# A change to a kernel

A Trainium2 kernel in Tile. Each change is traced through the code before it is run; then its result is given, and at the end why.

## The inputs

From the reference program:

~~~python
D_MODEL = 1024
BATCH = 1
SEQ = 256
DEPTH = 2
N_MIXERS = 2
N_A_LAYERS = (DEPTH + N_MIXERS - 1) // N_MIXERS
N_B_LAYERS = DEPTH // N_MIXERS
D_FF = 4 * D_MODEL
RMS_EPS = 1e-6
ROPE_THETA = 10000.0
N_MOD = 6
D_RNN = 1280
LRU_BLOCKS = 5
LRU_BLOCK = D_RNN // LRU_BLOCKS
CONV_WIDTH = 4
LRU_C = 8.0
N_HEADS = 16
HEAD_DIM = D_MODEL // N_HEADS
KV_DIM = HEAD_DIM
IDX_HEADS = 8
IDX_DIM = 64
TOPK_MAX = 256
Q_BLOCK = 128
B_WIDTHS = (N_HEADS * HEAD_DIM, KV_DIM, KV_DIM, IDX_HEADS * IDX_DIM, IDX_DIM, IDX_HEADS)
B_IN = sum(B_WIDTHS)
B_SPLITS = tuple(int(v) for v in np.cumsum(B_WIDTHS)[:-1])
GRID_W = 64
NA_HEADS = 8
NA_HEAD_DIM = 64
NA_WIN_ROWS = 8
NA_WIN_COLS = 16
NA_WIDTH = NA_HEADS * NA_HEAD_DIM
MLA_HEADS = 8
MLA_Q_RANK = 384
MLA_KV_RANK = 256
MLA_NOPE_DIM = 64
MLA_ROPE_DIM = 32
MLA_V_DIM = 64
MLA_WIDTH = MLA_HEADS * MLA_V_DIM
ROPE_BASE = 10000.0
N_EXPERTS = 16
EC_CAPACITY = 2
EXPERT_FF = 1024
PLE_DIM = 256
IN_COLS = sum(IN_SPLITS)
def setup_inputs(seed=0):
    out = dict(first_inputs(seed))
    for name, value in second_inputs(seed + 1).items():
        if name != "x":
            out[name + "_2"] = value
    return out
def setup_inputs(seed=0):
    import zlib
    import numpy as np
    out = dict(_drawn_inputs(seed))
    spreads = {}
    factors = {'norm_mix_g': 2.783,
     'norm_ffn_g': 2.921,
     'a_conv_b': 3.345,
     'a_gate_r_b': 8.0,
     'a_gate_i_b': 7.833,
     'b_q_norm_g': 8.0,
     'b_k_norm_g': 8.0,
     'norm_mix_2': 7.951,
     'na_rpb_2': 8.0,
     'mla_q_norm_2': 8.0,
     'mla_kv_norm_2': 8.0,
     'norm_moe_2': 7.766,
     'norm_ple_2': 8.0,
     'norm_final_2': 5.653}
    for name, (base, spread) in spreads.items():
        noise = np.random.default_rng([zlib.crc32(name.encode()), seed]).standard_normal(out[name].shape)
        drawn = base * np.exp(spread * noise) if base else spread * noise
        out[name] = __import__('jax').numpy.asarray(drawn.astype(out[name].dtype))
    for name, factor in factors.items():
        out[name] = (out[name] * factor).astype(out[name].dtype)
    return out
~~~

## The kernel

This version passes the check below. Parts that the changes do not touch are left out, as marked.

~~~python
from contextlib import ExitStack
import numpy as np
import concourse.bass as bass
import concourse.tile as tile
from concourse import mybir
from concourse._compat import with_exitstack
F32 = mybir.dt.float32
F32R = mybir.dt.float32r
AF = mybir.ActivationFunctionType
ALU = mybir.AluOpType
AX = mybir.AxisListType
PSUM = bass.MemoryType.PSUM
D = 1024
T = 256
NT = 2
NK = 8
# ... lines 17 to 22 left out
LOOK = 3
# ... lines 24 to 32 left out
NCOLS = _at
# ... lines 34 to 39 left out
NCONST = _at
NKEPT = CONST["dsa_c"][0]
def _constants():
# ... lines 43 to 57 left out
    rows, cols = np.floor(tok / 64), np.mod(tok, 64)
# ... lines 59 to 68 left out
def _layout(inp):
# ... lines 70 to 72 left out
    cols = np.empty((128, NCOLS), np.float32)
# ... lines 74 to 122 left out
    o["w_router"] = a["w_router_2"].reshape(2, NK, 128, 16).transpose(0, 2, 1, 3).reshape(2, 128, 128)
    return {k: np.ascontiguousarray(v) for k, v in o.items()}
class Stream:
# ... lines 126 to 133 left out
    def pump(self):
        while self.free and self.at < len(self.plan):
            key, parts = self.plan[self.at]
            slot = self.free.pop(0)
            for view, src in parts:
                DMAK[self.nc.sync.dma_start(out=view(slot), in_=src).ins.name] = key
            self.where[key] = slot
            self.at += 1
    def get(self, key):
        return self.where[key]
    def done(self, key):
        slot = self.where.pop(key)
        if any(slot is b for b in self.back):
            self.back = [b for b in self.back if b is not slot]
        elif self.want and any(slot is b for b in self.own):
            self.want -= 1
            self.held.append(slot)
        else:
            self.free.append(slot)
        self.pump()
# ... lines 154 to 167 left out
def rows(src, k0, k):
    return src[k0 * 128:(k0 + k) * 128, :].rearrange("(k p) n -> p k n", p=128)
@with_exitstack
def body(ctx: ExitStack, tc, A, out, dbg=None):
    nc = tc.nc
    ve, sc, gp, pe = nc.vector, nc.scalar, nc.gpsimd, nc.tensor
    ctx.enter_context(tc.manual_schedule())
    fix = ctx.enter_context(tc.tile_pool(name="fix", bufs=1))
# ... lines 176 to 178 left out
    bankA = [psp.tile([128, 512], F32, name=f"psA{i}") for i in range(4)]
    bankW = [psp.tile([128, 512], F32, name=f"psW{i}") for i in range(4)]
    xt = fix.tile([128, NK, T], F32, name="xt")
    class Parts:
        def __init__(self, halves, part):
            self.halves, self.part = halves, part
        def __getitem__(self, at):
            p, c, t = at
            first, n = (c.start, c.stop - c.start) if isinstance(c, slice) else (c, 1)
            o = 4 * self.part + first % 4
            assert o + n <= 4 * self.part + 4
            return self.halves[first // 4][p, slice(o, o + n) if isinstance(c, slice) else o, t]
    def tiles(name, dt, which=None):
        n, shape = {"act": (2, [128, NK, T + 2]), "act2": (2, [128, 8, T]), "spl": (LOOK + 1, [128, 2, SLOT // 2])}[name]
# ... lines 193 to 201 left out
    modc = fix.tile([128, 2, 48], F32, name="modc")
    condR = early[:, NCONST - NKEPT:NCONST - NKEPT + 256].rearrange("p (k n) -> p k n", n=32)
# ... lines 204 to 216 left out
        def matmul(self, *a, **k):
            r = _mm(*a, **k)
            counted["n"] = r.ins.name
            return r
        def transpose(self, *a, **k):
            r = _tr(*a, **k)
            counted["n"] = r.ins.name
            return r
    pe = PEC()
    MARKS.clear()
    def mark(nm):
        MARKS.append((nm, counted["n"]))
    def tmp():
        return tmpp.tile([128, 512], F32, name="tmp")
# ... lines 231 to 233 left out
    def psA():
        b = bankA.pop(0)
        bankA.append(b)
        return b
    def psW():
        b = bankW.pop(0)
        bankW.append(b)
        return b
# ... lines 242 to 247 left out
    def VC(name, i=0, n=None):
        o, w = COLS[name]
        return col[:, o + i:o + (w if n is None else i + n)]
    ident = C("ident")
    plan = []
    def load(key, *parts):
        plan.append((key, parts))
    def load_cols(key, src, c0, n):
        load(key, (V3(NK, n), src[:, c0:c0 + n].rearrange("(k p) n -> p k n", p=128)))
    def load_rows(key, src, k0, k):
        load(key, (V3(k, src.shape[1]), rows(src, k0, k)))
    ADA = ((0, 1), (3, 4), (2, 5))
    def load_ada_k(l, g, k):
        w = A["ada_w"][l][128 * k:128 * k + 128, :]
        a, b = ADA[g]
        load(("ada", l, g, k), (lambda s: s.rearrange("p (v n) -> p v n", v=2),
                                w.rearrange("p (v n) -> p v n", n=1024)[:, a:b + 1:b - a, :]))
    def load_ada(l, g):
        for k in range(NK):
            load_ada_k(l, g, k)
    def load_k512(key, src, c0):
        for i in range(2):
            load(key + (i,), (V3(4, 512), src[512 * i:512 * i + 512, c0:c0 + 512].rearrange("(k p) n -> p k n", p=128)))
    def load_ffn(l, side=lambda j: None):
        for j in range(16):
# ... lines 273 to 282 stand in the diff
            lru.append(("out", 0))
    lru += [("ri", 4), ("out", 1), ("out", 2), ("ada", 2), ("out", 3), ("out", 4)]
    nada = 0
    for what, n, *half in lru:
        if what == "in":
            load_cols(("ain", n, half[0]), A["a_w_in"][n], 256 * half[0], 256)
        elif what == "ri":
# ... lines 290 to 295 stand in the diff
                nada += 1
    def ada_beside(j):
        if 1 <= j < 9:
            load_ada_k(1, 1, j - 1)
        if 7 <= j < 15:
            load_ada_k(1, 0, j - 7)
    load_ffn(0, ada_beside)
    for k in range(4):
        load_ada_k(1, 2, k)
    load_k512(("bin", 1), A["b_w_in"], 200)
    load_cols(("bin", 0), A["b_w_in"], 0, 200)
    for i in range(2):
        load_k512(("bin", 2 + i), A["b_w_in"], 200 + 512 * (1 + i))
    for k in range(4, 8):
        load_ada_k(1, 2, k)
    for i in range(4):
        load_rows(("bout", i), A["b_w_out"], 2 * i, 2)
    load_ffn(1)
    for l in range(2):
        w = A["w_in_2"][l]
# ... lines 316 to 322 left out
        for i, n in enumerate((512, 256)):
            load(("wq", l, i), (V3(3, n), A["mla_wq_up_2"][l][:, 512 * i:512 * i + n].rearrange("(k p) n -> p k n", p=128)))
        load_rows(("wkv", l), A["mla_wkv_up_2"][l], 0, 2)
        for i in range(8):
            load_cols(("gate", l, i), w, 2208 + 256 * i, 256)
        for nm in ("na", "mla"):
            for i in range(2):
                load((nm + "o", l, i), (V3(4, 512), A[f"w_{nm}_o_2"][l][:, 512 * i:512 * i + 512]
                                        .rearrange("(k p) n -> p k n", p=128)))
        for i in range(4):
            load_rows(("wout", l, i), A["w_out_2"][l], 2 * i, 2)
        for e in range(16):
            if e == 12:
                load_rows(("plew", l), A["ple_w_2"][l], 0, 2)
            for nm in ("1", "3", "2"):
                for i in range(4):
                    load_rows(("moe" + nm, l, e, i), A[f"moe_w{nm}_2"][l, e], 2 * i, 2)
        for i in range(4):
            load_rows(("pleg", l, i), A["ple_gate_w_2"][l], 2 * i, 2)
    sc.dma_start(out=col, in_=A["cols"])
    sc.dma_start(out=con, in_=A["consts"][:, 0:NKEPT])
    gp.dma_start(out=xt, in_=A["xT"])
    gp.dma_start(out=early[:, 0:NCONST - NKEPT], in_=A["consts"][:, NKEPT:NCONST])
    st = Stream(nc, ring, plan)
    pieces = []
    def piece(key, view, last):
        pieces.append((key, view, last))
    def piece_cols(key, f, n, last, w=128):
        piece(key, lambda s: V3(NK, n)(s)[:, :, f * 128:f * 128 + w], last)
# ... lines 352 to 373 left out
    for what, n, *half in lru:
        if what == "in":
            pieces_cols(("ain", n, half[0]))
        elif what == "ri":
            pieces_gates(n)
        elif what == "out":
# ... lines 380 to 382 left out
    for i in range(4):
        piece(("bin", 0), lambda s, i=i: V3(NK, 200)(s)[:, 2 * i:2 * i + 2, :], i == 3)
# ... lines 385 to 419 left out
    def split_next():
        i = pos["split"]
        key, view, last = pieces[i]
        src = view(st.get(key))
        k, n = src.shape[1], src.shape[2]
        buf = spl.pop(0)
        spl.append(buf)
        h, lw = (buf[:, i, 0:k * n].rearrange("p (k n) -> p k n", n=n) for i in range(2))
        sc.activation(out=h, in_=src, func=AF.Copy)
        ve.tensor_tensor(out=lw, in0=src, in1=h.bitcast(F32), op=ALU.subtract)
        if last:
            st.done(key)
# ... lines 432 to 434 left out
    def use_piece(key, lag=0, pin=False):
        i = pos["use"]
        assert pieces[i][0] == key, (pieces[i][0], key)
        while pos["split"] <= i:
            split_next()
        while pos["split"] < len(pieces) and pos["split"] < i + len(spl) - lag and pieces[pos["split"]][0] in st.where:
            if any(i < b <= pos["split"] for b in barriers):
                break
            split_next()
        pos["use"] += 1
        buf = buf_of.pop(i)
        if pin:
            spl[:] = [b for b in spl if b is not buf]
            pinned.append(buf)
        return ready.pop(i)
# ... lines 450 to 452 left out
    def look_ahead(n=LOOK + 1):
        i = pos["use"]
        while pos["split"] < len(pieces) and pos["split"] < i + n and pieces[pos["split"]][0] in st.where:
            split_next()
    def mm3(ps, s_hi, s_lo, m_hi, m_lo, first, last):
        pe.matmul(ps, s_hi, m_hi, start=first, stop=False)
        pe.matmul(ps, s_lo, m_hi, start=False, stop=False)
        pe.matmul(ps, s_hi, m_lo, start=False, stop=last)
    def ws(ps, key, rhs, c0=0, pc=None):
        wh, wl = pc if pc is not None else use_piece(key)
        k, w = wh.shape[1], ps.shape[-1]
        for i in range(k):
            sl = slice(c0, c0 + 128)
            mm3(ps, wh[:, i, sl], wl[:, i, sl], rhs[0][:, i, 0:w], rhs[1][:, i, 0:w], i == 0, i == k - 1)
    def wm(banks, key, lhs, k0, ktot, kl=None, pc=None):
        wh, wl = use_piece(key) if pc is None else pc
        kk, ncol = wh.shape[1], wh.shape[2]
        kl = k0 if kl is None else kl
        for i in range(kk):
            k = k0 + i
            for tt in range(NT):
                xh = lhs[0][:, kl + i, tt * 128:tt * 128 + 128]
                xl = lhs[1][:, kl + i, tt * 128:tt * 128 + 128]
                for n, b in enumerate(banks[tt]):
                    w = min(512, ncol - 512 * n)
                    mm3(b[:, 0:w], xh, xl, wh[:, i, 512 * n:512 * n + w], wl[:, i, 512 * n:512 * n + w],
                        k == 0, k == ktot - 1)
    def ws_multi(outs, keys, rhs, behind):
        pcs = [use_piece(k, i) for i, k in enumerate(keys)]
        w = outs[0].shape[-1]
        for i in range(NK):
            for ps, (wh, wl) in zip(outs, pcs):
                mm3(ps, wh[:, i, 0:128], wl[:, i, 0:128], rhs[0][:, i, 0:w], rhs[1][:, i, 0:w], i == 0, i == NK - 1)
            behind(i)
    def open_group(ps):
        pe.matmul(ps, zero[:, 0:128], zero[:, 0:ps.shape[-1]], start=True, stop=False)
    def open_banks(banks):
        for b in banks:
            open_group(b)
    def chunk(banks, c):
        return banks[c // 2][:, T * (c % 2):T * (c % 2) + T]
    def wrow(banks, pc, c, m, last):
        wh, wl = pc
        mm3(chunk(banks, c), wh[:, 0, 128 * c:128 * c + 128], wl[:, 0, 128 * c:128 * c + 128], m[0], m[1],
            False, last and c % 2 == 1)
    def wrows(banks, key, m):
        pc = use_piece(key)
        for c in range(NK):
# ... lines 501 to 510 left out
    def last_rows(banks, keys, ms, stages, beside=None):
        pcs = [use_piece(k, i) for i, k in enumerate(keys)]
        def mm(p):
            for c in (2 * p, 2 * p + 1):
                for i, pc in enumerate(pcs):
                    wrow(banks, pc, c, ms[i], i == len(pcs) - 1)
# ... lines 517 to 519 left out
        ve.tensor_scalar(out=v, in0=ss, scalar1=1.0 / n, scalar2=EPS, op0=ALU.mult, op1=ALU.add)
# ... lines 521 to 530 left out
    def square_only(p):
        nst[p] = t = tmp()
        sc.activation(out=t, in_=flatc(pair(xt, p)), func=AF.Square)
# ... lines 534 to 539 left out
    def stat(p):
        if p == 2:
            nst["ps"] = psA() if nst.get("in_a") else psW()
# ... lines 543 to 550 left out
        ve.tensor_scalar(out=v, in0=nst["ps"][:, 0:2], scalar1=1.0 / D, scalar2=EPS, op0=ALU.mult, op1=ALU.add)
        gp.tensor_tensor(out=rr, in0=v, in1=mhalf[:, 0:2], op=ALU.pow)
    def row_of_r():
        ps = nst["ps"]
        for tt in range(NT):
            pe.matmul(ps[:, 128 + 128 * tt:256 + 128 * tt], rr[:, tt:tt + 1].broadcast_to([128, 128]), ident,
                      start=True, stop=True)
        sc.activation(out=rb, in_=ps[:, 128:384], func=AF.Copy)
    def hi_of(dst, a):
        def f(p):
            for c in (2 * p, 2 * p + 1):
                sc.activation(out=dst[0][:, c, 0:T], in_=xt[:, c, :], func=AF.Copy, scale=a[:, c:c + 1])
        return f
    def lo_of(dst, a):
        def f(p):
            for c in (2 * p, 2 * p + 1):
                ve.scalar_tensor_tensor(out=dst[1][:, c, 0:T], in0=xt[:, c, :], scalar=a[:, c:c + 1],
                                        in1=dst[0][:, c, 0:T].bitcast(F32), op0=ALU.mult, op1=ALU.subtract)
        return f
    def raw(add, dst, a):
        hi, lo = hi_of(dst, a), lo_of(dst, a)
# ... lines 572 to 582 left out
            row_of_r()
    def shift_col(dst, b):
        h, lw = (d[:, :, T:T + 2] for d in dst)
        b2 = b.unsqueeze(2).broadcast_to([128, NK, 2])
        sc.activation(out=h, in_=b2, func=AF.Copy)
        ve.tensor_tensor(out=lw, in0=b2, in1=h.bitcast(F32), op=ALU.subtract)
    low = misc[:, 0:2048]
# ... lines 590 to 597 stand in the diff
                c = 2 * p + u
                sc.activation(out=dst[0][:, c, 0:T], in_=z[:, c, :], func=AF.Identity, scale=a[:, c:c + 1], bias=b[:, c:c + 1])
                ve.tensor_scalar(out=t[:, T * u:T * u + T], in0=z[:, c, :], scalar1=a[:, c:c + 1], scalar2=b[:, c:c + 1],
                                 op0=ALU.mult, op1=ALU.add)
            ve.tensor_tensor(out=pair(dst[1], p), in0=t.rearrange("p (c t) -> p c t", t=T),
                             in1=pair(dst[0], p).bitcast(F32), op=ALU.subtract)
    def add_g(banks, g):
# ... lines 605 to 609 left out
    def split_to(hi, lo, ps, a=None):
        if a is None:
            sc.activation(out=hi, in_=ps, func=AF.Copy)
            ve.tensor_tensor(out=lo, in0=ps, in1=hi.bitcast(F32), op=ALU.subtract)
            return
        sc.activation(out=hi, in_=ps, func=AF.Copy, scale=a)
        ve.scalar_tensor_tensor(out=lo, in0=ps, scalar=a, in1=hi.bitcast(F32), op0=ALU.mult, op1=ALU.subtract)
    def transpose_to(dst, c0, src, nch):
        for c2 in range(nch // 2):
            ps = psW()
            for c in range(2):
                for tt in range(NT):
                    o = c * 256 + tt * 128
                    pe.transpose(ps[:, o:o + 128], src[:, tt, (2 * c2 + c) * 128:(2 * c2 + c) * 128 + 128], ident)
            k = c0 + 2 * c2
            split_to(dst[0][:, k:k + 2, :].rearrange("p k t -> p (k t)"),
                     dst[1][:, k:k + 2, :].rearrange("p k t -> p (k t)"), ps)
# ... lines 627 to 629 left out
    cond = VC("cond")
    sig = small(8)
    sc.activation(out=sig, in_=cond, func=AF.Sigmoid)
    ve.tensor_tensor(out=cond, in0=cond, in1=sig, op=ALU.mult)
    ve.tensor_copy(condR, cond.unsqueeze(2).broadcast_to([128, NK, 32]))
# ... lines 635 to 638 left out
    def ada_k(ps, l, g, k):
        w = st.get(("ada", l, g, k))
        for q in range(4):
            pe.matmul(ps[32 * q:32 * q + 32, :], condR[:, k, :], w[:, 512 * q:512 * q + 512],
                      start=k == 0, stop=k == NK - 1, tile_position=(0, 32 * q))
        st.done(("ada", l, g, k))
# ... lines 645 to 647 left out
    def ada_bias(l, g, cols):
        ve.tensor_tensor(out=mod_cols(modc[:, l, :], l, g), in0=cols, in1=mod_cols(VC("ada_b", 48 * l, 48), l, g),
                         op=ALU.add)
    def ada_fin(l, g, ps):
        t = tmp()
        sc.activation(out=t, in_=ps, func=AF.Copy)
        pt = psW()
# ... lines 655 to 665 stand in the diff
        c = cond[:, k:k + 1]
        if k == 0:
            ve.tensor_scalar(out=acc[:, sl], in0=w[:, sl], scalar1=c, scalar2=None, op0=ALU.mult)
        else:
            ve.scalar_tensor_tensor(out=acc[:, sl], in0=w[:, sl], scalar=c, in1=acc[:, sl], op0=ALU.mult, op1=ALU.add)
        if half:
            st.done(("ada", l, g, k))
    def ada_sum(acc, l, g):
        ps = psW()
        for j in range(16):
            pe.matmul(ps[:, j:j + 1], acc[:, 128 * j:128 * j + 128], sml[:, 4:5], start=True, stop=True)
        ada_bias(l, g, ps[:, 0:16].rearrange("p (v q j) -> p v q j", q=2, j=4))
    def modv(l, v):
        return modc[:, l, 8 * v:8 * v + 8]
    def gain_cols(l, v, g):
        a = sml[:, 416 + 8 * (v // 2):424 + 8 * (v // 2)]
        ve.scalar_tensor_tensor(out=a, in0=modv(l, v), scalar=1.0, in1=g, op0=ALU.add, op1=ALU.mult)
        return a
    def ffn(l, side, stages):
        first = [psW(), psW()]
        ws_multi([p[:, 0:T + 2] for p in first], [("f1", l, 0)] * 2, act, raw_behind)
        banks = [psA() for _ in range(4)]
        open_banks(banks)
        for n in range(32):
            if n < 2:
                ps = first[n]
            else:
                ps = psW()
                ws(ps[:, 0:T + 2], ("f1", l, n // 2), act)
            t = tmp()
# ... lines 696 to 708 left out
        last_rows(banks, [("f2", l, 15)] * 2, [[a[:, c, :] for a in act2] for c in (6, 7)],
                  stages(add_g(banks, modv(l, 5))), {4: lambda: look_ahead(3)})
    def second(l):
        s0, s1, s2, s3, s4 = st.take(5)
        if l == 0:
            st.give([low, early])
        na_z = misc[:, 2048:5120].rearrange("p (h e) -> p h e", h=8)
        gp.dma_start(out=misc[:, 2048:5120], in_=A["na_z"][l])
        wr = wrt[:, l, :].rearrange("p (k e) -> p k e", e=16)
        gm = VC("norm_moe_2", 8 * l, 8)
# ... lines 719 to 746 left out
        def na_s(h):
# ... lines 748 to 752 left out
            t = tmp()
            for tt in range(NT):
                sl = slice(256 * tt, 256 * tt + 256)
# ... lines 756 to 759 left out
            for tt in range(NT):
                sl = slice(256 * tt, 256 * tt + 256)
# ... lines 762 to 764 left out
        def ml_s(h):
# ... lines 766 to 769 left out
            t = tmp()
            ve.tensor_reduce(out=mx[:, h, :], in_=ps.rearrange("p (t s) -> p t s", t=NT), axis=AX.X, op=ALU.max)
            ve.tensor_scalar(out=mx[:, h, :], in0=mx[:, h, :], scalar1=-(96.0 ** -0.5), scalar2=None, op0=ALU.mult)
            for tt in range(NT):
                sl = slice(256 * tt, 256 * tt + 256)
# ... lines 775 to 777 left out
        def att_t(h):
            t = prob.pop(h)
            ps = psW()
            for kc in range(2):
                for tt in range(NT):
                    pe.transpose(ps[:, kc * 256 + tt * 128:kc * 256 + tt * 128 + 128],
                                 t[:, tt * 256 + kc * 128:tt * 256 + kc * 128 + 128], ident)
            pt = tmp()
            if h % 2:
                ve.tensor_copy(pt, ps)
            else:
                sc.activation(out=pt, in_=ps, func=AF.Copy)
            prob[h, "t"] = pt
        def att_pv(h, val):
            pt = prob.pop((h, "t"))
            if h == 0:
                prob["o"] = [psA(), psA()]
            for tt in range(NT):
                for kc in range(2):
                    pe.matmul(prob["o"][tt][:, 64 * h:64 * h + 64], pt[:, kc * 256 + tt * 128:kc * 256 + tt * 128 + 128],
# ... lines 798 to 805 left out
        va = [[psA()], [psA()]]
# ... lines 807 to 809 left out
        def v_evac():
            for tt in range(NT):
                sc.activation(out=na_v[:, tt, :], in_=va[tt][0], func=AF.Copy, scale=rr[:, tt:tt + 1])
        ssq = {}
        def f_lat(j):
            ps = psW()
            ws(ps[:, 0:256], ("lat", l, j // 2), act)
            g = VC("mla_q_norm_2", 3 * l + j, 1) if j < 3 else VC("mla_kv_norm_2", 2 * l + j - 3, 1)
# ... lines 818 to 904 left out
        def f_gate(i):
            dst = ga if i < 8 else gb
# ... lines 907 to 917 left out
        def f_out(nm, f):
            src, g = (oa, ga) if nm == "nao" else (ob, gb)
# ... lines 920 to 936 left out
        ps = [psW(), psW()]
        pcs = [use_piece(("naqk", l, k, 0), k, True) for k in range(2)]
# ... lines 939 to 1038 left out
        banks = [psA() for _ in range(4)]
# ... lines 1040 to 1068 left out
        ve.tensor_reduce(out=nm_, in_=psv, axis=AX.X, op=ALU.max)
        ve.scalar_tensor_tensor(out=nm_, in0=nm_, scalar=-1.0, in1=rr, op0=ALU.mult, op1=ALU.mult)
# ... lines 1071 to 1074 left out
        ve.tensor_tensor(out=aff, in0=lg, in1=rs.unsqueeze(2).broadcast_to([128, NT, 16]), op=ALU.mult)
        ps = psW()
# ... lines 1077 to 1090 left out
        src = ps[0:16, 0:256]
        for _ in range(4):
            ve.max(out=mx8[0:16], in_=src)
            ve.match_replace(out=af_t, in_to_replace=mx8[0:16], in_values=src, imm_value=-1.0)
            src = af_t
        ve.tensor_scalar(out=mk, in0=af_t, scalar1=-0.5, scalar2=None, op0=ALU.is_lt)
        w1_ = tmp()
        cum, sl_ = w1_[0:16, 0:256], w1_[0:16, 256:512]
        ve.tensor_tensor_scan(out=cum, data0=ones_row[0:16, :], data1=mk, initial=0.0, op0=ALU.mult, op1=ALU.add)
        ve.tensor_tensor(out=sl_, in0=cum, in1=mk, op=ALU.mult)
        ps = psW()
# ... lines 1102 to 1137 left out
        for e in range(16):
# ... lines 1139 to 1141 left out
            for j, nm in enumerate(("1", "3")):
                for i in range(4):
                    key = ("moe" + nm, l, e, i)
                    w = V3(2, 1024)(st.get(key))
                    for k in range(2):
                        for q in range(4):
                            pe.matmul(ph[32 * q:32 * q + 32, 256 * j:256 * j + 256], xg[:, 2 * i + k, 32 * el:32 * el + 32],
                                      w[:, k, 256 * q:256 * q + 256], start=(i == 0 and k == 0), stop=(i == 3 and k == 1),
                                      tile_position=(0, 32 * q))
                    st.done(key)
                    if e + j == 0 and i == 1:
                        gather(0, [1])
                if j == 0:
                    hs = tmp()
# ... lines 1156 to 1162 left out
            for j in range(2):
                pe.transpose(ps[:, 128 * j:128 * j + 128], hs[:, 256 + 128 * j:384 + 128 * j], ident)
            ht = tmp()
            sc.activation(out=ht[:, 0:256], in_=ps[:, 0:256], func=AF.Copy)
            po = psW()
            for i in range(4):
                key = ("moe2", l, e, i)
                w = V3(2, 1024)(st.get(key))
                for k in range(2):
                    kk = 2 * i + k
                    lh = ht[:, 128 * (kk % 2) + 32 * (kk // 2):128 * (kk % 2) + 32 * (kk // 2) + 32]
                    for q in range(4):
                        pe.matmul(po[32 * q:32 * q + 32, 0:256], lh, w[:, k, 256 * q:256 * q + 256],
                                  start=kk == 0, stop=kk == 7, tile_position=(0, 32 * q))
                st.done(key)
            for q in range(4):
                if q % 2:
                    ve.tensor_copy(o4[32 * el:32 * el + 32, 256 * q:256 * q + 256], po[32 * q:32 * q + 32, 0:256])
                else:
                    sc.activation(out=o4[32 * el:32 * el + 32, 256 * q:256 * q + 256], in_=po[32 * q:32 * q + 32, 0:256],
                                  func=AF.Copy)
            if e == 12:
                st.hold(2)
            if e == 13:
                st.reclaim(extra + [low] * l)
            if e == 14 and l == 0:
                st.hold(3)
            if el == 3:
                if g == 0:
                    banks = [psA() for _ in range(4)]
                    open_banks(banks)
# ... lines 1194 to 1196 left out
                if e == 15:
                    act[:], act2[:], spl[:] = tiles("act", F32R), tiles("act2", F32R), tiles("spl", F32R)
                    gple = VC("norm_ple_2", 8 * l, 8)
                    lo = lo_of(act, gple)
                    look_ahead(1)
                    def ple_in(p):
                        for c in (2 * p, 2 * p + 1):
                            sc.activation(out=act[0][:, c, 0:T], in_=chunk(banks, c), func=AF.Copy, scale=gple[:, c:c + 1])
                        ve.tensor_copy(flatc(pair(xt, p)), banks[p])
                        lo(p)
                        look_ahead(min(p + 2, 4))
# ... lines 1208 to 1211 left out
            if e == 12:
                t = tmp()
                rms = small(2)
                ve.reciprocal(rms, rr)
                for tt in range(NT):
                    sl = slice(128 * tt, 128 * tt + 128)
                    ve.tensor_scalar(out=t[:, sl], in0=ident, scalar1=rms[:, tt:tt + 1], scalar2=None, op0=ALU.mult)
                for c in range(NK):
                    for tt in range(NT):
                        sl = slice(128 * tt, 128 * tt + 128)
                        pe.matmul(chunk(banks, c)[:, sl], xn[:, tt, 128 * c:128 * c + 128], t[:, sl], start=False, stop=False)
            if e == 13:
                hold = st.take(2)
                pw = hold[0][:, 0:2048].rearrange("p (c t) -> p c t", t=T)
                pT = hold[1][:, 0:512].rearrange("p (k t) -> p k t", t=T)
                gp.dma_start(out=pT, in_=A["pT"][l].rearrange("(k p) t -> p k t", p=128))
                w = V3(2, 1024)(st.get(("plew", l)))
                for p in range(4):
# ... lines 1230 to 1235 left out
                    sc.activation(out=flatc(pair(pw, p)), in_=ps, func=AF.Copy, scale=0.5)
                st.done(("plew", l))
        dump(5 + 3 * l)
        mark('ple')
        banks = [psW() for _ in range(4)]
        nst["in_a"] = True
        open_banks(banks)
# ... lines 1243 to 1247 left out
        def ple_a(p):
            gt[p] = t = tmp()
# ... lines 1250 to 1257 left out
        if l == 0:
            last_rows(banks, [("pleg", l, 3)] * 2, ms_, [ple_a] + raw(ple_b, act, VC("norm_mix_2", 8, 8)), {4: lambda: look_ahead(3)})
        else:
            nf = VC("norm_final")
            po = [[psA(), psA()], [psA(), psA()]]
# ... lines 1263 to 1268 left out
            def fin_c(p):
                if p >= 2:
                    stat(p)
                for c in (2 * p, 2 * p + 1):
                    for tt in range(NT):
                        pe.transpose(po[tt][c // 4][:, 128 * (c % 4):128 * (c % 4) + 128],
                                     fx[:, c, 128 * tt:128 * tt + 128], ident)
# ... lines 1276 to 1279 left out
            for n in range(2):
                for tt in range(NT):
# ... lines 1282 to 1284 left out
                    else:
                        sc.activation(out=o_, in_=po[tt][n], func=AF.Copy, scale=r)
                    nc.sync.dma_start(out=out[tt * 128:tt * 128 + 128, 512 * n:512 * n + 512], in_=o_)
        nst["in_a"] = False
        if l == 0:
            st.held += hold
        else:
            st.give(hold)
        dump(6 + 3 * l)
# ... lines 1294 to 1316 stand in the diff
    c2 = sml[:, 448:458]
    bri = sml[:, 96:116]
    ta_, tb_, tc_ = sml[:, 48:58], sml[:, 64:74], sml[:, 80:90]
    ve.tensor_scalar(out=ta_, in0=lam, scalar1=-1.0, scalar2=None, op0=ALU.mult)
    ve.tensor_tensor(out=tb_, in0=ta_, in1=lam, op=ALU.min)
    sc.activation(out=tb_, in_=tb_, func=AF.Exp)
    ve.tensor_scalar(out=tc_, in0=tb_, scalar1=2.0, scalar2=None, op0=ALU.add)
    ve.reciprocal(tc_, tc_)
    ve.tensor_tensor(out=tb_, in0=tb_, in1=tc_, op=ALU.mult)
    ve.tensor_tensor(out=tc_, in0=tb_, in1=tb_, op=ALU.mult)
    ve.tensor_scalar(out=c8, in0=tc_, scalar1=1.0 / 15, scalar2=1.0 / 13, op0=ALU.mult, op1=ALU.add)
    for d in (11, 9, 7, 5, 3, 1):
        ve.tensor_tensor(out=c8, in0=c8, in1=tc_, op=ALU.mult)
        ve.tensor_scalar(out=c8, in0=c8, scalar1=1.0 / d, scalar2=None, op0=ALU.add)
    ve.tensor_tensor(out=c8, in0=c8, in1=tb_, op=ALU.mult)
    ve.tensor_scalar(out=c8, in0=c8, scalar1=2.0, scalar2=None, op0=ALU.mult)
    ve.tensor_scalar(out=ta_, in0=ta_, scalar1=0.0, scalar2=None, op0=ALU.max)
    ve.tensor_tensor(out=c8, in0=c8, in1=ta_, op=ALU.add)
    ve.tensor_scalar(out=nc4, in0=c8, scalar1=-4.0, scalar2=None, op0=ALU.mult)
    ve.tensor_scalar(out=c2, in0=c8, scalar1=2.0, scalar2=None, op0=ALU.mult)
    ve.tensor_scalar(out=bri, in0=col[:, COLS["br"][0]:COLS["br"][0] + 20], scalar1=0.5, scalar2=None, op0=ALU.mult)
    held = st.take(4)
    class Chunks:
        def __init__(self, at, where):
            self.at, self.where = at, where
        def __call__(self, c, n=1):
            i = self.at + c
            s = self.where[i // 8]
            return s[:, (i % 8) * T:(i % 8 + n) * T].rearrange("p (c t) -> p c t", t=T)
    bx = Chunks(0, [misc[:, 0:2048], misc[:, 2048:3072]])
    bg, br_, bi_ = Chunks(0, held), Chunks(10, held), Chunks(20, held)
    xbp = [misc[:, 4096 + 520 * i:4616 + 520 * i].rearrange("p (c t) -> p c t", t=T + 4) for i in range(2)]
# ... lines 1349 to 1356 stand in the diff
        return x.rearrange("p c t -> p (c t)")
    def lru_g1(n):
# ... lines 1359 to 1365 stand in the diff
    def lru_g2(n):
        z = zt[n]
        gbf = flat(bg(2 * n, 2))
        sc.activation(out=z, in_=z, func=AF.Tanh, scale=float(np.sqrt(2.0 / np.pi)))
        ve.scalar_tensor_tensor(out=gbf, in0=z, scalar=1.0, in1=gbf, op0=ALU.add, op1=ALU.mult)
    def lru_ri(n, g):
        pc = use_piece(("ag", n))
        ps = psW()
        for f in range(2):
            ws(ps[:, f * 256:f * 256 + 256], None, hT2[n % 2], c0=f * 128, pc=pc)
        dst = br_ if g == 0 else bi_
        for f in range(2):
            c = 2 * n + f
            sc.activation(out=dst(c)[:, 0, :], in_=ps[:, f * 256:f * 256 + 256], func=AF.Tanh, scale=0.5,
# ... lines 1380 to 1394 left out
        sc.activation(out=r_, in_=r_, func=AF.Sqrt)
        ve.scalar_tensor_tensor(out=r_, in0=a_, scalar=1.0, in1=r_, op0=ALU.add, op1=ALU.mult)
        ve.tensor_tensor(out=u_, in0=u_, in1=r_, op=ALU.mult)
# ... lines 1398 to 1403 left out
        ve.tensor_tensor(out=g_, in0=g_, in1=r_, op=ALU.mult)
    def lru_y(n):
        y = hT2[2 + n % 2]
        sc.activation(out=y[0], in_=bg(2 * n, 2), func=AF.Copy, scale=0.25)
        ve.scalar_tensor_tensor(out=flat(y[1]), in0=flat(bg(2 * n, 2)), scalar=0.25, in1=flat(y[0]).bitcast(F32),
                                op0=ALU.mult, op1=ALU.subtract)
    def lru_in(n, half, f):
        if f == 0:
            pss[half] = psW()
        ws(pss[half][:, f * 256:f * 256 + 256], ("ain", n, half), act)
# ... lines 1414 to 1420 stand in the diff
        xb = xbp[n % 2]
        for f in range(2):
            c = 2 * n + f
            o = bx(c)[:, 0, :]
            ve.tensor_scalar(out=o, in0=xb[:, f, 1:1 + T], scalar1=VC("conv_w", c, 1), scalar2=VC("conv_b", c, 1),
                             op0=ALU.mult, op1=ALU.add)
            for j in range(1, 4):
                ve.scalar_tensor_tensor(out=o, in0=xb[:, f, 1 + j:1 + j + T], scalar=VC("conv_w", 10 * j + c, 1),
                                        in1=o, op0=ALU.mult, op1=ALU.add)
    def lru_xc(n):
        h = hT2[n % 2]
        sc.activation(out=h[0], in_=bx(2 * n, 2), func=AF.Copy)
        ve.tensor_tensor(out=h[1], in0=bx(2 * n, 2), in1=h[0].bitcast(F32), op=ALU.subtract)
    zbuf = [held[3][:, 1536:2048], misc[:, 2560:3072]]
    zt = {}
    ab = keep_bank()
    nada = 0
    def lru_ada(n):
        nonlocal nada
        for _ in range(n):
            ada_k(ab, 0, 1 + nada // 8, nada % 8)
            nada += 1
            if nada % 8 == 0:
                ada_fin(0, nada // 8, ab)
    def lru_out(n):
        for i in range(2):
            wrows(banks, ("aout", n), [a[:, i, :] for a in hT2[2 + n % 2]])
    for n in range(5):
        if n:
# ... lines 1450 to 1476 stand in the diff
    lru_a(3)
    lru_b(3)
    for g in range(2):
        lru_ri(4, g)
    lru_scan(3)
    lru_g2(4)
    lru_out(1)
# ... lines 1484 to 1489 left out
    bankW.append(ab)
    lru_out(3)
    lru_y(4)
    fA = gain_cols(0, 4, VC("norm_ffn_g", 0, 8))
    shift_col(act, modv(0, 3))
    last_rows(banks, [("aout", 4)] * 2, [[a[:, c, :] for a in hT2[2]] for c in range(2)],
              raw(add_g(banks, modv(0, 2)), act, fA))
    st.give(held)
# ... lines 1498 to 1501 left out
    def ada_side(n):
# ... lines 1503 to 1508 left out
        if n == 16:
            ab1.append(keep_bank())
        if n >= 16 and n % 2 == 0:
            ada_k(ab1[0], 1, 0, (n - 16) // 2)
        if n == 24:
            st.hold(3)
        if n == 30:
            ada_fin(1, 0, ab1[0])
            bankW.append(ab1[0])
# ... lines 1518 to 1534 left out
    cq, sq, ck, sk = [take_cols(misc, at, NT, 64) for _ in range(4)]
    wv, m8 = take_cols(misc, at, NT, 8), take_cols(misc, at, NT, 8)
    rq, rsum, tmx = [take_cols(misc, at, NT, 16) for _ in range(3)]
    vq = take_cols(misc, at, NT, 8)
    kvr, kv2, kv3 = [take_cols(misc, at, 2) for _ in range(3)]
    gp.dma_start(out=gq, in_=A["qk_g"])
    gp.dma_start(out=wrt, in_=A["w_router"].rearrange("l p n -> p l n"))
    dc = C("dsa_c").rearrange("p (t n) -> p t n", t=NT)
    dsn = C("dsa_s").rearrange("p (t n) -> p t n", t=NT)
    def tables():
# ... lines 1545 to 1549 left out
        for l in range(2):
            w = wrt[:, l, :].rearrange("p (k e) -> p k e", e=16)
            gp.tensor_tensor(out=w, in0=w, in1=VC("norm_moe_2", 8 * l, 8).unsqueeze(2).broadcast_to([128, NK, 16]), op=ALU.mult)
# ... lines 1553 to 1557 left out
    held = st.take(3)
    hA = gain_cols(1, 1, VC("norm_mix_g", 8, 8))
    ab = keep_bank()
    ada_k(ab, 1, 2, 0)
    stat(2)
    ada_k(ab, 1, 2, 1)
    stat(3)
    rstd()
    look_ahead(2)
    row_of_r()
    for k in range(2, 4):
        ada_k(ab, 1, 2, k)
    def z_and_split(p):
        norm_z(p)
        if p:
            look_ahead(p + 1)
    normed(act, hA, modv(1, 0), z_and_split)
# ... lines 1575 to 1588 left out
    def rope(dst, src, c, s, H):
        n = H * 64
        t1 = tmp()[:, 0:n].rearrange("p (h e) -> p h e", e=64)
        t2 = tmp()[:, 0:n].rearrange("p (h e) -> p h e", e=64)
        def bc(x):
            return x.unsqueeze(1).broadcast_to([128, H, x.shape[-1]])
        ve.tensor_tensor(out=t1, in0=src, in1=bc(c), op=ALU.mult)
        ve.tensor_tensor(out=t2[:, :, 0:32], in0=src[:, :, 32:64], in1=bc(s[:, 0:32]), op=ALU.mult)
        ve.tensor_tensor(out=t2[:, :, 32:64], in0=src[:, :, 0:32], in1=bc(s[:, 32:64]), op=ALU.mult)
        ve.tensor_tensor(out=dst, in0=t1, in1=t2, op=ALU.add)
# ... lines 1599 to 1601 left out
    def k_side(i):
        if i == 0:
# ... lines 1604 to 1607 left out
            for h in range(8):
                if h % 2:
                    sc.activation(out=diag[:, 1, h, :], in_=ident, func=AF.Copy, scale=wv[:, 1, h:h + 1])
                else:
                    ve.tensor_scalar(out=diag[:, 1, h, :], in0=ident, scalar1=wv[:, 1, h:h + 1], scalar2=None, op0=ALU.mult)
            for h in range(8):
                gp.tensor_scalar(out=diag[:, 0, h, :], in0=ident, scalar1=wv[:, 0, h:h + 1], scalar2=None, op0=ALU.mult)
        elif i == 1:
            t = tmp()
# ... lines 1617 to 1622 left out
        elif i == 2:
# ... lines 1624 to 1628 left out
    bi = [[psA()], [psA()]]
# ... lines 1630 to 1637 left out
        sc.activation(out=kk_n[:, tt, 0:200], in_=bk[tt][0][:, 0:200], func=AF.Copy)
    k_side(0)
    def k_transposes(i):
        ps = psW()
        for tt in range(NT):
            pe.transpose(ps[:, tt * 128:tt * 128 + 128], (dup, dup2)[i][:, tt].rearrange("p u n -> p (u n)"), ident)
        sc.activation(out=(ki_t, k_t)[i], in_=ps[:, 0:256], func=AF.Copy)
    def heads_t(dst, src, c2):
        ps = psW()
# ... lines 1647 to 1651 left out
        sc.activation(out=flat2(dst[:, 2 * c2:2 * c2 + 2, :]), in_=ps, func=AF.Copy)
# ... lines 1653 to 1655 left out
        ps = psW()
# ... lines 1657 to 1661 left out
        sc.activation(out=t, in_=ps[:, 0:n], func=AF.Relu, scale=0.125)
# ... lines 1663 to 1691 left out
    def q_rope(hh, tts=range(NT)):
        for tt in tts:
            src = q_n[:, tt, 8 * hh:8 * hh + 8]
# ... lines 1695 to 1739 left out
        ps = [psW(), psW()]
# ... lines 1741 to 1770 left out
    def dsa_pv(j):
        po = psW()
        for tt, kcs in ((1, (0, 1)), (0, (0,))):
            for u in range(2):
                pt = pt_buf[(2 * j + u) % 4]
# ... lines 1776 to 1781 left out
        ve.tensor_tensor(out=o_n[:, :, 128 * j:128 * j + 128].rearrange("p t (h e) -> p t h e", e=64),
                         in0=po[:, 0:256].rearrange("p (t h e) -> p t h e", t=NT, e=64),
                         in1=ri.unsqueeze(3).broadcast_to([128, NT, 2, 64]), op=ALU.mult)
    def dsa_o(j):
        ps = psW()
# ... lines 1787 to 1846 left out
~~~

## The check

Each version is built for the chip and then run in the instruction-level simulator with its race detector on. The run must end, and the outputs must be finite and agree with the reference within bounds. A version can fail by a data race, a semaphore race, a deadlock, NaN or inf, wrong values, a read of memory that it has not written, or a refusal by the build. The simulator fills memory that was never written with NaN and refuses most reads of bytes that still belong to an earlier tile. Tile gives a tile its slot at its first write; tiles of one tag take their slots in the order in which the code first writes them, while other ready work may be reordered; a deadlock over slots is found when the kernel is built.

## Change 1, to the kernel above

~~~diff
--- before.py
+++ after.py
@@ -273,10 +273,19 @@
             load_cols(("f1", l, j), A["ffn_w1"][l], 256 * j, 256)
             load_rows(("f2", l, j), A["ffn_w2"][l], 2 * j, 2)
             side(j)
-    load_ada(0, 0)
+    def load_ada_half(h):
+        w = A["ada_w"][0]
+        for k in range(0, NK, 2):
+            parts = []
+            for i in range(2):
+                src = w[128 * (k + i):128 * (k + i) + 128, 0:2048].rearrange("p (v n) -> p v n", v=2)
+                parts.append((lambda s, i=i: s[:, 1024 * i:1024 * i + 1024].rearrange("p (v n) -> p v n", v=2),
+                              src[:, :, 512 * h:512 * h + 512]))
+            load(("ada0", h, k), *parts)
+    load_ada_half(0)
     lru = []
     for n in range(5):
-        lru += [("in", n, 0), ("in", n, 1), ("ada", 2 if n == 0 else 3)]
+        lru += [("in", n, 0), ("in", n, 1)] + [("ada0", 1)] * (n == 0) + [("ada", 2 if n == 0 else 3)]
         if n:
             lru.append(("ri", n - 1))
         if n == 3:
@@ -290,6 +299,8 @@
             load_rows(("ag", n), A["a_gates"][n], 0, 4)
         elif what == "out":
             load_rows(("aout", n), A["a_w_out"], 2 * n, 2)
+        elif what == "ada0":
+            load_ada_half(n)
         else:
             for _ in range(n):
                 load_ada_k(0, 1 + nada // 8, nada % 8)
@@ -590,8 +601,8 @@
     z = low.rearrange("p (c t) -> p c t", t=T)
     def norm_z(p):
         ve.tensor_tensor(out=pair(z, p), in0=pair(xt, p), in1=rb.unsqueeze(1).broadcast_to([128, 2, T]), op=ALU.mult)
-    def normed(dst, a, b, pre):
-        for p in range(4):
+    def normed(dst, a, b, pre, pairs=range(4)):
+        for p in pairs:
             pre(p)
             t = tmp()
             for u in range(2):
@@ -655,11 +666,23 @@
         for j in range(4):
             pe.transpose(pt[:, j * 128:j * 128 + 128], t[:, j * 128:j * 128 + 128], ident)
         ada_bias(l, g, pt.rearrange("p (j v q i) -> p v q j i", v=2, q=2, i=32)[:, :, :, :, 0])
-    def ada_mm(l, g):
-        ps = psW()
-        for k in range(NK):
-            ada_k(ps, l, g, k)
-        ada_fin(l, g, ps)
+    def ada0_k(ps, h, k):
+        w = st.get(("ada0", h, k))
+        for i in range(2):
+            for q in range(4):
+                pe.matmul(ps[32 * q:32 * q + 32, 0:256], condR[:, k + i, :], w[:, 1024 * i + 256 * q:1024 * i + 256 * q + 256],
+                          start=k + i == 0, stop=k + i == NK - 1, tile_position=(0, 32 * q))
+        st.done(("ada0", h, k))
+    def ada0_fin(h, ps):
+        t = tmp()
+        sc.activation(out=t[:, 0:256], in_=ps[:, 0:256], func=AF.Copy)
+        pt = psW()
+        for j in range(2):
+            pe.transpose(pt[:, j * 128:j * 128 + 128], t[:, j * 128:j * 128 + 128], ident)
+        def cols(x):
+            return x.rearrange("p (v h q j) -> p v h q j", h=2, q=2, j=2)[:, 0:2, h]
+        ve.tensor_tensor(out=cols(modc[:, 0, :]), in0=pt[:, 0:256].rearrange("p (j v q i) -> p v q j i", j=2, v=2, i=32)[:, :, :, :, 0],
+                         in1=cols(VC("ada_b", 0, 48)), op=ALU.add)
     def ada_ve(acc, l, g, k, half):
         w = st.get(("ada", l, g, k))
         sl = slice(1024 * half, 1024 * half + 1024)
@@ -1294,23 +1317,32 @@
     mark('ada00')
     st.hold(4)
     ab = psW()
-    for k in range(4):
-        ada_k(ab, 0, 0, k)
+    ada0_k(ab, 0, 0)
     for p in range(4):
         square(p)
     stat(2)
     stat(3)
     rstd()
-    for k in range(4, 6):
-        ada_k(ab, 0, 0, k)
+    ada0_k(ab, 0, 2)
     row_of_r()
     for p in range(4):
         norm_z(p)
-    for k in range(6, 8):
-        ada_k(ab, 0, 0, k)
-    ada_fin(0, 0, ab)
-    hA = gain_cols(0, 1, VC("norm_mix_g", 0, 8))
-    normed(act, hA, modv(0, 0), lambda p: look_ahead(min(p, 3)))
+    first = [psA() for _ in range(4)]
+    for h in range(2):
+        if h:
+            ab = psW()
+            ada0_k(ab, 1, 0)
+            ada0_k(ab, 1, 2)
+        for k in (4, 6):
+            ada0_k(ab, h, k)
+        ada0_fin(h, ab)
+        hA = gain_cols(0, 1, VC("norm_mix_g", 0, 8))
+        normed(act, hA, modv(0, 0), (lambda p: look_ahead(min(p + 1, 4))) if h == 0 else (lambda p: None), (2 * h, 2 * h + 1))
+        if h == 0:
+            pcs = [use_piece(("ain", 0, i // 2), i) for i in range(4)]
+        for k in range(4 * h, 4 * h + 4):
+            for ps, (wh, wl) in zip(first, pcs):
+                mm3(ps[:, 0:T], wh[:, k, 0:128], wl[:, k, 0:128], act[0][:, k, 0:T], act[1][:, k, 0:T], k == 0, k == 7)
     lam = VC("lam")
     c8 = sml[:, 16:26]
     nc4 = sml[:, 32:42]
@@ -1349,8 +1381,6 @@
     for t in xbp:
         gp.memset(t[:, :, 0:4], 0.0)
     mark('lru')
-    banks = [psA() for _ in range(4)]
-    open_banks(banks)
     hT2 = [[a[:, 2 * i:2 * i + 2, :] for a in act2] for i in range(4)]
     pss = {}
     def flat(x):
@@ -1359,7 +1389,11 @@
         t = tmp()
         zt[n] = z = zbuf[n % 2]
         gbf = flat(bg(2 * n, 2))
-        sc.activation(out=gbf, in_=pss["g"], func=AF.Copy)
+        if n:
+            sc.activation(out=gbf, in_=pss["g"], func=AF.Copy)
+        else:
+            for f in range(2):
+                sc.activation(out=gbf[:, T * f:T * f + T], in_=first[2 + f][:, 0:T], func=AF.Copy)
         sc.activation(out=t, in_=gbf, func=AF.Square)
         ve.tensor_scalar(out=t, in0=t, scalar1=0.044715, scalar2=1.0, op0=ALU.mult, op1=ALU.add)
         gp.tensor_tensor(out=z, in0=t, in1=gbf, op=ALU.mult)
@@ -1414,7 +1448,7 @@
     def lru_evac(n):
         if n == 0:
             for f in range(2):
-                sc.activation(out=xbp[0][:, f, 4:4 + T], in_=two[f][:, 0:T], func=AF.Copy)
+                sc.activation(out=xbp[0][:, f, 4:4 + T], in_=first[f][:, 0:T], func=AF.Copy)
             return
         sc.activation(out=xbp[n % 2][:, :, 4:4 + T], in_=pss[0].rearrange("p (c t) -> p c t", t=T), func=AF.Copy)
     def lru_conv(n):
@@ -1450,27 +1484,28 @@
             lru_in(n, 0, 0)
             lru_g2(n - 1)
             lru_in(n, 0, 1)
-        else:
-            two = [psW(), psW()]
-            ws_multi([p[:, 0:T] for p in two], [("ain", 0, 0)] * 2, act, lambda k: None)
         lru_evac(n)
         if n >= 2:
             lru_a(n - 2)
-        lru_in(n, 1, 0)
+        if n:
+            lru_in(n, 1, 0)
         lru_conv(n)
         if n >= 2:
             lru_b(n - 2)
-        lru_in(n, 1, 1)
+        if n:
+            lru_in(n, 1, 1)
+            pss["g"] = pss[1]
         if n >= 2:
             lru_scan(n - 2)
         lru_xc(n)
-        pss["g"] = pss[1]
         lru_g1(n)
         lru_ada(2 if n == 0 else 3)
         if n:
             for g in range(2):
                 lru_ri(n - 1, g)
         if n == 3:
+            banks = [psA() for _ in range(4)]
+            open_banks(banks)
             lru_out(0)
         if n >= 2:
             lru_y(n - 2)
~~~

### Trace

**Step 1. Hunks in order.**
- Plan head: `load_ada(0, 0)` (8 slots) becomes `load_ada_half(0)` (4 slots, two k chunks each). `("ada0", 1)` enters `lru` after the first two `("in", 0, ·)`.
- `elif what == "ada0"` loads half 1.
- `normed` gains `pairs`.
- `ada_mm` goes. `ada0_k` (PSUM columns 0:256, four column tiles) and `ada0_fin` (writes part of `modc[:, 0, :]`) arrive.
- Prologue: a two-trip loop over h, with `first` = four psA banks, `hA = gain_cols(...)` in each trip, and four pieces multiplied in two K halves.
- `banks`/`open_banks` move to n == 3.
- `lru_g1` and `lru_evac` read `first` at n = 0. `lru_in(0, ·)` and `two` go.

**Step 2. Does each slot hold what `ada0_k` reads?** The view `s[:, 1024 * i:1024 * i + 1024]` split (v n) is [128, 2, 512], and the source `src[:, :, 512 * h:512 * h + 512]` is [128, 2, 512]. `i=i` binds the loop variable. Two DMAs fill 2048 columns. `ada0_k` reads `1024 * i + 256 * q`, so q = 0, 1 are v = 0 and q = 2, 3 are v = 1. The last q ends at 2048. The layout agrees.

**Step 3. Accumulation in `ab`.** `start=k + i == 0` is true for chunk 0 only, once per quadrant; stop is at chunk 7. The Trainium skill's PSUM page says a first matmul clears a bank's bits only on the quadrants it writes, so the four starts do not clear one another. All 128 partitions of columns 0:256 are written.

**Step 4. Does `ada0_fin` put columns in the right places?** After the transposes, `pt[p, 128*j + 32*q' + i]` holds local column 256*q' + 128*j + p. With q' = 2v + q, the global column is 1024v + 512h + 256q + 128j + p, which is chunk 8v + 4h + 2q + j. The target view `(v h q j)` with `[:, 0:2, h]` gives 8v + 4h + 2q + j. Input `(j v q i)` has 2·2·2·32 = 256 elements. The shapes on both sides are [128, 2, 2, 2], one input is in PSUM, and VectorE may read it. For h = 0 the written columns of `modc[:, 0, :]` are 0..3 and 8..11; for h = 1 they are 4..7 and 12..15.

**Step 5. What does `gain_cols` read in trip h = 0?** The call is `hA = gain_cols(0, 1, VC("norm_mix_g", 0, 8))`. Its body issues `ve.scalar_tensor_tensor(out=a, in0=modv(l, v), scalar=1.0, in1=g, ...)`, where `modv(0, 1)` is `modc[:, 0, 8:16]`. Per step 4, only 8..11 have been written. Do earlier lines write 12..15? `modc = fix.tile([128, 2, 48], F32, name="modc")` is a fresh tile in a pool with one buffer. Its printed writers are `ada_bias`, which first runs through `ada_fin` or `ada_sum` later, and `ada0_fin`. Trip h = 1 comes after. In the old order `ada_fin(0, 0, ab)` wrote all of v = 0 and v = 1 before the single `gain_cols`, so nothing there needed a memset. No printed line clears `modc`; a clear in omitted setup lines cannot be excluded.

**Step 6. Is the bad half consumed?** Columns 4..7 of `a` (sml 420:424) become (NaN + 1)·g. `normed(..., (0, 1))` uses `a[:, c:c + 1]` for c = 0..3, and `b` = `modv(0, 0)` at c = 0..3 is written. Trip 1 rewrites all 8 columns before c = 4..7 are used. The output would stay right, but the read of four unwritten columns per partition has already happened, and it is on every schedule, because the only writer follows in program order.

**Step 7. Stream slots.** `st.hold(4)` diverts the first four releases. Half 0 releases exactly four, so `st.take(4)` is supplied. The next plan entries are ain (0,0) and (0,1), so they need six slots in all before anything is recycled. In a ring of six, once all four pieces are split, both ain slots return and feed half 1. The ring length is left out; with six or more slots this runs, and later phases holding five slots beside live weights suggest more.

**Step 8. Split buffers.** `spl` has LOOK + 1 = 4 buffers. Trips p = 0, 1 look ahead to 1 and 2. `use_piece(..., i)` with lags 0, 1, 2, 3 bounds the split position at 0+4, 1+3, 2+2 and 3+1, always 4. Piece 4 is thus not split while `pcs` is in use; trip h = 1 passes a no-op `pre`. Pieces are 8·128 = 1024 wide, equal to SLOT/2.

**Step 9. PSUM banks.** psW rotation: `ab` takes W0, `stat` W1, first `pt` W2, second `ab` W3, second `pt` W0, whose copy into `t` was issued earlier. `first` takes four separate A banks, each started at k == 0 and stopped at k == 7, with no other start on those banks between. `banks` at n == 3 takes the same four after `lru_evac(0)` and `lru_g1(0)` have read them; tile dependencies order the new writes behind these reads. `lru_out(0)` follows `open_banks`, so each accumulation starts from the zero matmul.

**Step 10. Removed n = 0 calls.** `lru_evac(0)` reads `first[0]`, `first[1]` (piece ain (0,0)); `lru_g1(0)` reads `first[2]`, `first[3]` (ain (0,1)). For n ≥ 1, `pss["g"] = pss[1]` precedes `lru_g1`. The piece position is 4 when `lru_in(1, 0, 0)` asks for ("ain", 1, 0), which matches the piece order, since the printed arms make no piece for ada0.

**Step 11. Weighing.** Layout, banks and split buffers hold. The certain fault is the first `gain_cols`, reading `modc[:, 0, 12:16]` one trip before it is written. The NaN it makes is a consequence of that read, so the unwritten read ranks first. The doubt is an omitted clear of `modc`, or a check tolerant of an unused NaN. The forecast is a failure by a read of unwritten memory.

Verdict before the run: it reads memory that it has not written, or goes out of bounds (chance of passing: 23 in 100).

### Result

The version read memory that it had not written, or went out of bounds.

~~~text
RuntimeError: Attempt to read data for sbuf tensor modc_86 (id: 15) accessed memory that's partially uninitialized
~~~

## Trying a fix

Step 5 found it: the message's `modc_86` is `modc`, and the partially uninitialized read is `modv(0, 1)` in trip h = 0, where columns 12..15 lack a write. The gain must cover only chunks 4h..4h+3; `gain_cols` is the narrowest place, with defaults for other callers.

~~~diff
--- before.py
+++ after.py
@@ -701,7 +701,8 @@
     def modv(l, v):
         return modc[:, l, 8 * v:8 * v + 8]
-    def gain_cols(l, v, g):
+    def gain_cols(l, v, g, c0=0, n=8):
         a = sml[:, 416 + 8 * (v // 2):424 + 8 * (v // 2)]
-        ve.scalar_tensor_tensor(out=a, in0=modv(l, v), scalar=1.0, in1=g, op0=ALU.add, op1=ALU.mult)
+        ve.scalar_tensor_tensor(out=a[:, c0:c0 + n], in0=modv(l, v)[:, c0:c0 + n], scalar=1.0, in1=g[:, c0:c0 + n],
+                                op0=ALU.add, op1=ALU.mult)
         return a
     def ffn(l, side, stages):
@@ -1337,5 +1338,5 @@
             ada0_k(ab, h, k)
         ada0_fin(h, ab)
-        hA = gain_cols(0, 1, VC("norm_mix_g", 0, 8))
+        hA = gain_cols(0, 1, VC("norm_mix_g", 0, 8), 4 * h, 4)
         normed(act, hA, modv(0, 0), (lambda p: look_ahead(min(p + 1, 4))) if h == 0 else (lambda p: None), (2 * h, 2 * h + 1))
         if h == 0:
~~~

Trip 0 now reads `modc[:, 0, 8:12]` and trip 1 reads 12:16, each just after `ada0_fin` writes it; `normed` uses exactly the matching gain and bias columns. The patch adds no tile or instruction. The remaining risk is a fault later in the changed prologue or in `lru`, such as a race over `first` or the stream slots, which the early stop hid. Steps 4, 8 and 9 make that unlikely, so a pass is expected. Chance of passing: 85 in 100.

The patched version passed the check.

The run confirms that the narrowed gain removes the unwritten read, and that no further fault stops the check; the patched version was not run on a chip. This cures the fault: each trip computes only the four gain columns that its `normed` call uses. It adds no order and gives up no part of the change. The default arguments leave the other printed callers at full width, and none of them shows the same slip.

## Why change 1 failed

The deciding rule is the check's own: a VectorE read of unwritten memory is refused, whether or not the result is used. Before the change, `ada_fin(0, 0, ab)` filled v = 0 and v = 1 completely ahead of the single full-width `gain_cols`.

By the code, the pairs (0, 1) never use the bad gains, and trip 1 recomputes them. A chip would compute the same used values (not run).

The trace in hindsight. The forecast of the failure was right. Step 5 decided it, by setting the width that `gain_cols` reads against the columns written so far.

Recounted, these hold: the chunk index 8v + 4h + 2q + j of step 4, the `sml` columns 420:424 of step 6, and the split bound of 4 in all four `use_piece` calls of step 8.

The failing run settles the doubt about an omitted clear of `modc`: none covers all of the columns read. Step 7's need for six slots is too strict: `done` calls `pump`, so the slot of ain (0,0), freed once its own pieces are split, can take ain (0,1), and five slots serve. Six let both loads stand beside the four held slots. Step 7 rested on the unprinted ring length and step 8 on the unprinted value of `SLOT`. The patched version passed with the same stream order, split buffers and banks, so those doubts close for the check. Step 6's claim that the output would stay right was not tested, because the failing version stopped at the read.

To carry over. When a producer is split into halves inside a loop, list the columns that each trip has written and compare them with the full width that every helper called in that trip reads, including results that nobody uses yet.
